# A change to a kernel

A Trainium2 kernel in raw Bass. Each change is traced through the code before it is run; then its result is given, and at the end why.

## The inputs

From the reference program:

~~~python
D_MODEL = 1024
BATCH = 1
SEQ = 512
DEPTH = 1
GRID_W = 64
HEAD_DIM = 64
A_HEADS = D_MODEL // (2 * HEAD_DIM)
A_KV_HEADS = A_HEADS // 4
A_WINDOW = 128
A_BLOCK = 128
B_HEADS = D_MODEL // (2 * HEAD_DIM)
B_KH_MAX = 8
B_KW = 16
D_FF = 4 * D_MODEL
EPS = 1e-6
A_WIDTH = A_HEADS * HEAD_DIM
A_KV_WIDTH = A_KV_HEADS * HEAD_DIM
B_WIDTH = B_HEADS * HEAD_DIM
IN_WIDTH = A_WIDTH + 2 * A_KV_WIDTH + 3 * B_WIDTH + 2 * D_MODEL
DEPTH_2 = 2
N_HEADS = D_MODEL // 128
QK_NOPE_DIM = 64
QK_ROPE_DIM = 32
QK_HEAD_DIM = QK_NOPE_DIM + QK_ROPE_DIM
V_HEAD_DIM = 64
ATTN_WIDTH = N_HEADS * V_HEAD_DIM
Q_LORA_RANK = D_MODEL // 4
KV_LORA_RANK = D_MODEL // 4
ROPE_THETA = 10000.0
Q_BLOCK = 128
FOURIER_WIDTH = D_MODEL // 2
FOURIER_GROUP_DIM = 128
N_FOURIER_GROUPS = FOURIER_WIDTH // FOURIER_GROUP_DIM
N_BRANCHES = 2
NORM_EPS = 1e-6
IN_WIDTH_2 = (Q_LORA_RANK + KV_LORA_RANK + QK_ROPE_DIM + ATTN_WIDTH
            + 2 * FOURIER_WIDTH + N_BRANCHES * D_MODEL)
def setup_inputs(seed=0):
    out = dict(first_inputs(seed))
    for name, value in second_inputs(seed + 1).items():
        if name != "x":
            out[name + "_2"] = value
    return out
def setup_inputs(seed=0):
    import zlib
    import numpy as np
    out = dict(_drawn_inputs(seed))
    spreads = {}
    factors = {'norm_mix': 8.0,
     'b_gate': 8.0,
     'sink': 8.0,
     'rpb': 6.852,
     'norm_mlp': 3.139,
     'norm_final': 2.822,
     'norm_g_2': 4.31,
     'q_latent_g_2': 8.0,
     'kv_latent_g_2': 8.0,
     'w_uq_2': 3.374,
     'q_head_g_2': 8.0,
     'k_head_g_2': 8.0,
     'b_merge_2': 8.0}
    for name, (base, spread) in spreads.items():
        noise = np.random.default_rng([zlib.crc32(name.encode()), seed]).standard_normal(out[name].shape)
        drawn = base * np.exp(spread * noise) if base else spread * noise
        out[name] = __import__('jax').numpy.asarray(drawn.astype(out[name].dtype))
    for name, factor in factors.items():
        out[name] = (out[name] * factor).astype(out[name].dtype)
    return out
~~~

## The kernel

This version passes the check below. Parts that the changes do not touch are left out, as marked.

~~~python
from contextlib import ExitStack
import numpy as np
import concourse.bass as bass
from concourse import mybir
F32 = mybir.dt.float32
F32R = mybir.dt.float32r
ALU = mybir.AluOpType
ACT = mybir.ActivationFunctionType
AX_X = mybir.AxisListType.X
P = 128
SEQ = 512
D = 1024
KT = D // P
TT = SEQ // P
HEADS = 8
HD = 64
HALF = HEADS // 2
# ... lines 18 to 20 left out
QK = 96
NOPE = 64
ROPE = 32
# ... lines 24 to 29 left out
SCOL = 256
GB = 4
# ... lines 32 to 40 left out
B_KEYS = (slice(0, 2), slice(1, 3), slice(2, 4), slice(3, None, -3))
# ... lines 42 to 59 left out
S_A, S_B, S_N2, S_NF, S_L, SL = 2, 34, 66, 68, 69, 36
U_A, U_B, U_L, UL = 0, 32, 64, 32
AHEAD = 3
# ... lines 63 to 69 stand in the diff
X_AT = ((0, 1, 2), (3, 4, 5), (6, 7), ())
PAR_DMAS = 6 + LAYERS * 9
class Num:
    def __init__(self, k, *terms):
        self.k, self.terms = k, tuple(t for t in terms if not isinstance(t[0], int))
        self.k += sum(t[0] * t[1] for t in terms if isinstance(t[0], int))
    def __add__(self, n):
        return Num(self.k + n, *self.terms)
    def __sub__(self, n):
        return self + (-n)
    def __mod__(self, m):
        assert all(per % m == 0 for _, per in self.terms)
        return self.k % m
    def __floordiv__(self, m):
        assert all(per % m == 0 for _, per in self.terms)
        return Num(self.k // m, *((r, per // m) for r, per in self.terms))
    def __mul__(self, m):
        return Num(self.k * m, *((r, per * m) for r, per in self.terms))
    def due(self):
        return self.k > 0
    def value(self):
        v = self.k
        for r, per in self.terms:
            v = r * per + v
        return v
# ... lines 95 to 98 left out
        K = Core()
        K.a, K.out = a, out
# ... lines 101 to 117 left out
def allocate(nc, ctx, K):
# ... lines 119 to 122 left out
    K.lp_all = sb("lp_all", [P, LAYERS, LP_N], F32)
    K.r4 = sb("r4", [P, TT], F32)
    K.v4 = sb("v4", [P, TT], F32)
    K.d4 = sb("d4", [P, TT], F32)
    K.lat_v = sb("lat_v", [P, 2 * TT], F32)
    K.lat_d = sb("lat_d", [P, 2 * TT], F32)
    K.lat_r = sb("lat_r", [P, 2 * TT], F32)
    K.nm = sb("nm", [P, 4], F32)
    raw0 = (nc.sbuf_base + 31) // 32 * 32
    assert raw0 % 2048 == 0
    K.raw = sb("raw", [P, 2, SLAB], F32)
    K.w = sb("w", [P, 2, 2, SLAB], F32R)
    K.x = sb("x", [P, KT, SEQ], F32)
    K.gx = sb("gx", [P, 2, KT, SEQ], F32R)
    K.rstd = sb("rstd", [P, SEQ], F32)
    K.sumsq = sb("sumsq", [P, SEQ], F32)
    K.sq = sb("sq", [P, 2, SEQ], F32)
    K.t = sb("t", [P, 3, SEQ], F32)
    p0 = nc.sbuf_base
# ... lines 142 to 145 left out
    K.ident = sb("ident", [P, P], F32)
    K.ones = sb("ones", [P, P], F32)
    K.rope = sb("rope", [P, TT, ROPE], F32)
    K.head_gain = sb("head_gain", [P, 2, 4], F32)
    K.lp = sb("lp", [P, LP_N], F32)
    K.hs = sb("hs", [P, 2, TT * HEADS], F32)
    K.hd_ = sb("hd_", [P, 2, TT * HEADS], F32)
    K.hr = sb("hr", [P, 2, TT * HEADS], F32)
    K.gains = sb("gains", [P, 4, KT], F32)
    K.norm_all = sb("norm_all", [P, LAYERS + 1, KT], F32)
    K.norm_next = sb("norm_next", [P, KT], F32)
    K.bg = sb("bg", [P, 2 * KT], F32)
    K.sink = sb("sink", [P, HEADS], F32)
    K.den = sb("den", [P, 4], F32)
    K.rden = sb("rden", [P, 4], F32)
    K.prior = sb("prior", [P, TT], F32)
    K.prior2 = sb("prior2", [P, TT], F32)
    K.zeros = sb("zeros", [P, 1], F32)
    K.spare = sb("spare", [P, 1], F32)
    K.unused = sb("unused", [P, 1], F32)
    def at(name, kb, shape, dt, start=None):
        off = (a0 if start is None else start) + kb * 1024
        return nc.alloc_sbuf_tensor_at(name, shape, dt, offset=int(off))
    pt0 = at("pt0", 0, [P, 2, TT, 2, P], F32R, p0)
    K.pt = {"L": [pt0, at("pt1_l", 0, [P, 2, TT, 2, P], F32R, raw0)]}
    K.pt["A"] = K.pt["B"] = [pt0, at("pt1", 0, [P, 2, TT, 2, P], F32R, raw0 + SLAB * 4)]
    K.hsq = at("hsq", 0, [P, 2, HEADS * QK], F32, p0)
    K.sraw = at("sraw", 0, [P, SCOL + SEQ], F32, p0)
    K.outside = at("outside", 6, [P, TAB // P], F32, p0)
    K.rt = at("rt", 6, [P, 2, 2 * P], F32, p0)
    K.qa = at("qa", 0, [P, 2, HALF, SEQ], F32R)
    K.qsa = at("qsa", 0, [P, 2, HALF, SEQ], F32R)
    K.ka = at("ka", 16, [P, 2, SEQ], F32R)
    K.ka1 = at("ka1", 0, [P, 2, SEQ], F32R, raw0)
    K.va = at("va", 20, [P, 2, TT, P], F32R)
    K.qb = at("qb", 24, [P, 2, HALF, SEQ], F32R)
    K.qsb = at("qsb", 24, [P, 2, HALF, SEQ], F32R)
    K.kvb = at("kvb", 40, [P, 2 * 2 * HALF * SEQ], F32R)
    K.kb1 = K.w[:, 0, :, :].rearrange("p h (t s) -> p h t s", t=HALF)
    n = 2 * HALF * SEQ
    K.kb = K.kvb[:, 0:n].rearrange("p (h t s) -> p h t s", h=2, t=HALF)
    K.vb = K.kvb[:, n:2 * n].rearrange("p (h t s) -> p h t s", h=2, t=TT)
    K.big = K.kvb[:, :].rearrange("p (h t s) -> p h t s", h=2, t=KT)
    K.biasa = at("biasa", 74, [P, 2, 3 * P], F32)
    K.biasb = at("biasb", 77, [P, 2, 3, KH * WINDOW], F32)
    K.sig1 = at("sig1", 74, [P, 4, SEQ], F32)
    K.sumsq_f = at("sumsq_f", 0, [P, SEQ], F32)
    K.sq_f = at("sq_f", 2, [P, 2, SEQ], F32)
    K.xin = at("xin", 24, [P, TT, D], F32)
    K.xout = at("xout", 0, [P, TT, D], F32)
    K.v = at("v", 0, [P, 2, TT, SEQ], F32R)
    K.vp = at("vp", 0, [P, TT, HEADS, 2, HD], F32R)
    K.qk = at("qk", 16, [P, 2, TT, HEADS * QK], F32)
    K.ab = at("ab", 40, [P, 2, 2, TT, SCOL], F32R)
    K.qkh = K.ab[:, :, :, :, :].rearrange("p r h t s -> p (r h t s)").rearrange(
        "p (r q h s) -> p r q h s", r=2, q=2, h=2)
    K.u = at("u", 56, [P, 2, 4, SEQ], F32R)
    K.kpe = at("kpe", 78, [P, SEQ], F32)
    K.z = at("z", 72, [P, 4, SEQ], F32)
    K.sw = at("sw", 80, [P, 2, SCOL], F32R)
    K.alt = at("alt", 82, [P, SEQ], F32R)
    K.sig2 = at("sig2", 16, [P, 4, SEQ], F32)
# ... lines 208 to 213 stand in the diff
    K.S = [ctx.enter_context(nc.psum_tensor(f"S{i}", [P, 512], F32)) for i in range(2)]
    K.T = [ctx.enter_context(nc.psum_tensor(f"T{i}", [P, 512], F32)) for i in range(2)]
    K.tabs = [nc.dram_tensor(f"bias_table{i}", (TAB,), F32).ap() for i in range(2)]
    K.rows = nc.dram_tensor("bias_rows", (3 * BLOCK * BIAS_ROWS * WINDOW,), F32).ap()
    K.x_in = [semaphore(f"x_in{i}") for i in range(4)]
    K.qa_in = [semaphore(f"qa_in{i}") for i in range(4)]
    K.qa_used = semaphore("qa_used")
    K.gain_full = semaphore("gain_full")
    K.gain0_ok = semaphore("gain0_ok")
    K.ident_in = semaphore("ident_in")
    K.gain_in = semaphore("gain_in")
    K.par_in = semaphore("par_in")
    K.ones_ok = semaphore("ones_ok")
    K.zero_ok = semaphore("zero_ok")
    K.tab_filled = semaphore("tab_filled")
    K.tab_in = semaphore("tab_in")
    K.w_hi = semaphore("w_hi")
    K.w_lo = semaphore("w_lo")
    K.group_in = semaphore("group_in")
    K.group_hi = semaphore("group_hi")
    K.group_lo = semaphore("group_lo")
    K.fold_ok = semaphore("fold_ok")
    K.va_full = semaphore("va_full")
    K.ka1_in = semaphore("ka1_in")
    K.ka_in = semaphore("ka_in")
    K.kb1_in = semaphore("kb1_in")
    K.kb_in = semaphore("kb_in")
    K.pt_zero = semaphore("pt_zero")
    K.tile_full = semaphore("tile_full")
    K.tile_out = semaphore("tile_out")
    K.split_hi = semaphore("split_hi")
    K.split_lo = semaphore("split_lo")
    K.s_full = semaphore("s_full")
    K.s_taken = semaphore("s_taken")
    K.sq_ok = semaphore("sq_ok")
    K.sum_ok = semaphore("sum_ok")
    K.gx_hi = semaphore("gx_hi")
    K.gx_lo = semaphore("gx_lo")
    K.stat_sqrt = semaphore("stat_sqrt")
    K.prior_ok = semaphore("prior_ok")
    K.prior_diag = semaphore("prior_diag")
    K.prior_full = semaphore("prior_full")
    K.prior_taken = semaphore("prior_taken")
    K.gain_ok = semaphore("gain_ok")
    K.next_ok = semaphore("next_ok")
    K.stat_rec = semaphore("stat_rec")
    K.stat_diag = semaphore("stat_diag")
    K.x_gain = semaphore("x_gain")
    K.x_fin = semaphore("x_fin")
    K.exp_ok = semaphore("exp_ok")
# ... lines 264 to 355 left out
class Heads:
    def __init__(self, K, kind, layer=0):
# ... lines 358 to 364 left out
        self.f0 = Num(F_L + 40, (layer, FL)) if kind == "L" else None
        self.K = K
    def where(self, n):
        h, i = n // TT % HEADS, n % TT
        lo, hi = {"A": (max(0, i - 1), min(TT, i + 2)), "B": B_CHUNKS[i], "L": (0, TT)}[self.at(n)]
        return h // 2, h % 2, i, lo, hi
    def at(self, n):
        return self.kind[n // (HEADS * TT)]
# ... lines 373 to 381 stand in the diff
        return self.u0 // 2 + m + 1
    def last_of(self, n):
        return (n - 6) // TT if n >= 6 and n % TT == 2 else None
    def turned(self, n):
        h = n // TT + 2
        return h if self.kind == "L" and n % TT == TT - 1 and h < HEADS else None
# ... lines 388 to 391 left out
    def first(self, n):
        return 1 if self.at(n) == "A" else 0
# ... lines 394 to 401 left out
def program_sync(nc, sp, K):
# ... lines 403 to 599 left out
    for t in range(TT):
        sp.wait_ge(K.tile_out, g_end + 2 * t + 2)
        sp.dma_start(os_[:, t, :], K.xout[:, t, :]).then_inc(K.out_done, 16)
    sp.wait_ge(K.out_done, 16 * TT)
def program_pool(nc, pool, K):
    nc.gpsimd.memset(K.outside[:, :], MASKED).then_inc(K.zero_ok, 1)
    nc.gpsimd.memset(K.ones[:, :], 1.0).then_inc(K.ones_ok, 1)
    def sums(norm):
        for k in range(1, KT):
# ... lines 609 to 611 left out
            nc.gpsimd.tensor_tensor(K.sumsq[:, :], K.sumsq[:, :], K.sq[:, k % 2, :], ALU.add).then_inc(K.sum_ok, 1)
    def probabilities(A):
        for n in range(A.total):
            _, _, _, lo, hi = A.where(n)
            c = slice(A.first(n), A.first(n) + (hi - lo) * P)
            pool.wait_ge(K.rden_ok, (A.u0 + n + 1).value())
            p = K.t[:, n % 3, c]
            nc.gpsimd.tensor_tensor(p, p, K.rden[:, n % 4:n % 4 + 1].broadcast_to([P, (hi - lo) * P]),
# ... lines 620 to 625 stand in the diff
                clear_a()
            if A.at(n) == "B":
# ... lines 628 to 638 left out
    def scaled_x(k):
        pool.wait_ge(K.prior_taken, 1)
        pool.wait_ge(K.x_gain, k + 1)
        nc.gpsimd.tensor_tensor(K.x[:, k, :], K.x[:, k, :], K.sumsq[:, :], ALU.mult).then_inc(K.x_fin, 1)
    def mixed(sig, h0, g0):
        for m in range(2):
            pool.wait_ge(K.tile_out, (g0 + 4 + 2 * m + 2).value())
# ... lines 646 to 655 left out
    def rotate(l, q, i):
# ... lines 657 to 665 left out
        if r.due():
            pool.wait_ge(K.rope_ok, r.value())
        nc.gpsimd.tensor_tensor(ra, x1, sin, ALU.mult).then_inc(K.rope_ok, 1)
        nc.gpsimd.tensor_tensor(rb, x2, sin, ALU.mult).then_inc(K.rope_ok, 1)
        nc.gpsimd.tensor_tensor(x1, x1, cos, ALU.mult).then_inc(K.rope_ok, 1)
        nc.gpsimd.tensor_tensor(x2, x2, cos, ALU.mult).then_inc(K.rope_ok, 1)
        pool.wait_ge(K.rope_ok, (r + 4).value())
        nc.gpsimd.tensor_tensor(x1, x1, rb, ALU.subtract).then_inc(K.rope_ok, 1)
        nc.gpsimd.tensor_tensor(x2, x2, ra, ALU.add).then_inc(K.rope_ok, 1)
    def key_scaled(l, h):
        if h == 0:
            pool.wait_ge(K.head_scaled, l + 1)
            pool.wait_ge(K.rope_ok, 24 * (l + 1))
        v = K.qk[:, 1, :, h * QK:(h + 1) * QK]
        r = K.hr[:, 1, :].rearrange("p (t h) -> p t h", t=TT)[:, :, h:h + 1]
        nc.gpsimd.tensor_tensor(v, v, r.broadcast_to([P, TT, QK]), ALU.mult).then_inc(K.key_ok, 1)
    def z_summed(l, t):
        for e in range(2):
# ... lines 684 to 691 stand in the diff
        c = slice(i * n, (i + 1) * n)
        if i == 0:
            pool.wait_ge(K.w_hi, (j + 1 + QA_MORE).value())
        if i == TT - 1:
            pool.wait_ge(K.w_lo, (j + QA_MORE).value())
            pool.wait_ge(K.low_ok, (TT - 1) * (l + 1))
        nc.gpsimd.tensor_tensor(K.w[:, s, 1, c], K.raw[:, s, c], K.w[:, s, 0, c].bitcast(F32),
                                ALU.subtract).then_inc(K.w_lo if i == TT - 1 else K.low_ok, 1)
    def silu_f(l, t):
        pool.wait_ge(K.sig_ok, (sig_num(l, t) + 1).value())
        nc.gpsimd.tensor_tensor(K.z[:, t, :], K.z[:, t, :], sig_f(K, t), ALU.mult).then_inc(K.pool_ok, 1)
# ... lines 703 to 716 left out
    for l in range(LAYERS):
        for i, (one, two) in enumerate(((K.sq[:, 0, :], K.sq[:, 1, :]), (K.hsq[:, 0, 0:SEQ], K.hsq[:, 1, 0:SEQ]))):
# ... lines 719 to 723 left out
            rotate(l, q, 1)
        for t in range(4):
# ... lines 726 to 734 stand in the diff
                z_summed(l, HALF - 1)
            pool.wait_ge(K.sig_ok, (sig_num(l, 4 + t) + 1).value())
            nc.gpsimd.tensor_tensor(K.sq[:, t % 2, :], K.sq[:, t % 2, :], K.t[:, t % 3, :],
                                    ALU.mult).then_inc(K.pool_ok, 1)
            pool.wait_ge(K.pool_ok, Num(4 + 2 * t + 1, (l, 12)).value())
            if t in (0, HALF - 1):
                pool.wait_ge(K.z_sum, l * HALF + (HALF - 1 if t == 0 else HALF))
            nc.gpsimd.tensor_tensor(K.t[:, t % 3, :], K.sq[:, t % 2, :], K.z[:, t, :],
                                    ALU.mult).then_inc(K.pool_ok, 1)
# ... lines 744 to 752 left out
def program_act(nc, act, K):
# ... lines 754 to 761 left out
    def load_table(function):
        nc.scalar.activation(K.unused[:, :], K.ident[:, 0:1], function)
# ... lines 764 to 776 left out
    def final_tile(k, ready):
        act.wait_ge(K.tile_out, ready.value())
# ... lines 779 to 785 left out
        nc.scalar.activation(K.gx[:, 0, k, :], K.x[:, k, :], ACT.Copy,
# ... lines 787 to 790 left out
    def hi(dst, src):
        nc.scalar.activation(dst, src, ACT.Copy).then_inc(K.split_hi, 1)
    def qk_hi(A, h):
        for q in range(2):
# ... lines 795 to 801 stand in the diff
            width = A.first(n) + (hi_ - lo) * P
            act.wait_ge(K.s_taken, (S + n + 1).value())
            if (U + n - 2).due():
                act.wait_ge(K.trans_full, (U + n - 2).value())
            nc.scalar.activation(K.t[:, n % 3, 0:width], K.sq[:, n % 2, 0:width], ACT.Exp, bias=K.nm[:, n % 4:n % 4 + 1],
                                 scale=-1.0, accum_out=K.den[:, n % 4:n % 4 + 1]).then_inc(K.exp_ok, 1)
        def out_hi(h):
            act.wait_ge(K.pv_done, A.pairs(2 * h + 1).value())
            t, e = h % HEADS // 2, h % 2
            r = slice(e * HD, (e + 1) * HD)
            q = K.qa if A.at(h * TT) == "A" else K.qb
            nc.scalar.activation(A.rows(h, q[r, 0, t, :]), A.in_order(h, K.G[A.g_out(h) % GB][r, :]),
                                 ACT.Copy).then_inc(K.y_hi, 1)
        def half_out(h):
            act.wait_ge(K.pv_done, A.pairs(2 * h + 1).value())
            moved = 2 * 16 * (A.layer * HALF + h // 2)
            if moved:
# ... lines 819 to 834 stand in the diff
                (half_out if A.kind == "L" else out_hi)(A.last_of(n))
            if n + 2 < A.total and (n or meanwhile is None):
                exps(n + 2)
# ... lines 838 to 840 left out
            if A.pairs(m - 2).due():
                act.wait_ge(K.pv_done, A.pairs(m - 2).value())
            nc.scalar.activation(K.pt[A.at(n)][m % 2][:, 0, lo:hi_, e, :],
                                 K.T[(U + n) % 2][:, 0:(hi_ - lo) * P].rearrange("p (k c) -> p k c", c=P),
                                 ACT.Copy).then_inc(K.pt_hi, 1)
# ... lines 846 to 935 left out
    for l in range(LAYERS):
# ... lines 937 to 963 left out
        for i in range(4):
            if i < 2:
                split(j + 6 + i, f + 20 + 2 * i)
            for k in range(2 * i, 2 * i + 2):
                if k == 5:
                    split(j + 9, f + 26, cut=dft_part)
                for n in HEAD_SQUARES[k]:
                    q, t = divmod(n, TT)
                    act.wait_ge(K.tile_out, (g + (4, 12)[q] + 2 * t + 2).value())
# ... lines 973 to 978 left out
                if i < 2:
                    for m in {0: (), TT - 1: (TT - 2, TT - 1)}.get(k, (k - 1,)):
# ... lines 981 to 983 left out
                        hi(K.u[:, 0, m, :], K.sq[:, m % 2, :])
                else:
                    act.wait_ge(K.tile_out, (g + 20 + k + 1).value())
                    act.wait_ge(K.split_lo, (h + 12 + TT).value())
                    sigmoid(sig_f(K, k - 4), K.z[:, k - 4, :])
# ... lines 989 to 998 stand in the diff
                for half in range(2):
                    act.wait_ge(K.tile_full, (f + gi + 1).value())
                    c = ab_columns(half)
                    nc.scalar.activation(K.ab[:, grp % 2, 0, 2 * half:2 * half + 2, c],
# ... lines 1003 to 1022 stand in the diff
        for i in range(2):
            split(j + 11 + i, f + 56 + 2 * i)
            for t in range(2 * i, 2 * i + 2):
                act.wait_ge(K.pool_ok, Num(4 + 2 * t - 2, (l, 12)).value())
                act.wait_ge(K.tile_out, (g + 64 + t + 1).value())
                sigmoid(K.sq[:, t % 2, :], K.t[:, t % 3, :])
# ... lines 1029 to 1043 left out
def program_vector(nc, dve, K):
# ... lines 1045 to 1057 left out
    def lo_gain(dst, src, gain, hi, done):
        nc.vector.scalar_tensor_tensor(out=dst, in0=src, scalar=gain, in1=hi.bitcast(F32), op0=ALU.mult,
                                       op1=ALU.subtract).then_inc(done, 1)
# ... lines 1061 to 1065 left out
    def psum(g):
        return K.G[g % GB]
    def normed(dst, g, f, scale=1.0, to=("",)):
        full(f)
        places = zip(in_places(to, dst, psum(g)[:, :]), in_places(to, dst, K.rstd[:, :]))
        for (dst, src), (_, rstd) in places:
            if to[0] == "vb":
                part = nc.vector.tensor_tensor(dst, src, rstd, ALU.mult)
# ... lines 1074 to 1102 left out
    def layer_stat(l, s, meanwhile):
# ... lines 1104 to 1111 left out
        nc.vector.tensor_tensor(K.prior2[:, :], K.prior[:, :], K.prior[:, :], ALU.mult).then_inc(K.prior_ok, 1)
        dve.wait_ge(K.s_full, (s + 1).value())
        dve.wait_ge(K.prior_ok, Num(2, (l, 4)).value())
        nc.vector.scalar_tensor_tensor(out=K.v4[:, :], in0=K.S[s % 2][:, 0:TT], scalar=1.0 / D, in1=K.prior2[:, :],
                                       op0=ALU.mult, op1=ALU.mult).then_inc(K.s_taken, 1)
# ... lines 1117 to 1121 left out
        nc.vector.tensor_tensor(K.r4[:, :], K.r4[:, :], K.prior[:, :], ALU.mult).then_inc(K.prior_ok, 1)
        dve.wait_ge(K.prior_ok, Num(4, (l, 4)).value())
        spread(s)
        dve.wait_ge(K.prior_full, 1)
        nc.vector.tensor_copy(K.sumsq[:, :], K.T[1][:, :]).then_inc(K.prior_taken, 1)
    def qk_lo(A, h):
        for q in range(2):
# ... lines 1129 to 1135 stand in the diff
            h, kind = n // TT % HEADS, A.at(n)
            t, e, i, b0, b1 = A.where(n)
            c = slice(A.first(n), A.first(n) + (b1 - b0) * P)
            first, scale = 3.0e38, -1.0
            if (U + n - 1).due():
                dve.wait_ge(K.exp_ok, (U + n - 1).value())
            if kind == "A":
# ... lines 1143 to 1146 left out
                first = K.sink[:, head:head + 1]
# ... lines 1148 to 1158 left out
        def rden(n):
            c = slice(n % 4, n % 4 + 1)
            dve.wait_ge(K.exp_ok, (U + n + 1).value())
            nc.vector.reciprocal(K.rden[:, c], K.den[:, c]).then_inc(K.rden_ok, 1)
        def out(h):
# ... lines 1164 to 1168 left out
            nc.vector.tensor_tensor(A.rows(h, q[r, 1, t, :]), A.in_order(h, psum(g)[r, :]),
                                    A.rows(h, q[r, 0, t, :]).bitcast(F32), ALU.subtract).then_inc(K.tile_out, 1)
# ... lines 1171 to 1176 left out
                                    K.pt[A.at(n)][m % 2][:, 0, b0:b1, e, :].bitcast(F32), ALU.subtract).then_inc(K.pt_lo, 1)
        if A.kind == "L":
# ... lines 1179 to 1195 stand in the diff
                scores(n + AHEAD)
            if A.kind != "L" and A.last_of(n) is not None:
                out(A.last_of(n))
            if n + 2 < total:
                rden(n + 2)
            low(n)
        if A.kind != "L":
# ... lines 1203 to 1231 left out
    def in_lo(k):
        _, _, form, to = IN_TILES[k]
        src = K.T[turns(k) % 2][:, :] if form == "turn" else in_src(K, k)
        if form == "q":
            dve.wait_ge(K.split_hi, H_IN + k + 1)
            for high, low, of in in_halves(K, to, src):
                part = nc.vector.tensor_tensor(low, of, high.bitcast(F32), ALU.subtract)
# ... lines 1239 to 1317 left out
    for l in range(LAYERS):
# ... lines 1319 to 1397 left out
        for i in range(4):
# ... lines 1399 to 1402 left out
            for k in range(2 * i, 2 * i + 2):
# ... lines 1404 to 1408 left out
                if k == HEAD_ROOT - 1:
                    dve.wait_ge(K.head_red, Num(2 * TT, (l, 2 * TT)).value())
                    nc.vector.tensor_scalar(K.hs[:, :, :], K.hs[:, :, :], 1.0 / QK, EPS, ALU.mult, ALU.add).then_inc(K.head_v, 1)
# ... lines 1412 to 1428 left out
                if k == HEAD_ROOT:
                    head_roots()
# ... lines 1431 to 1437 stand in the diff
            nc.vector.tensor_copy(y[:, 0::half], of[:, 0:half + 1:half]).then_inc(K.tile_out, 1)
        gi, ab, heads = 28, 0, Heads(K, "L", l)
        for stage, grp in FOURIER:
            if stage == "dim":
                for half in range(2):
                    ab += 1
                    c = ab_columns(half)
                    part = K.ab[:, grp % 2, :, 2 * half:2 * half + 2, c]
                    dve.wait_ge(K.ab_hi, Num(ab, (l, 8)).value())
                    nc.vector.tensor_tensor(part[:, 1], psum(g + gi)[:, :].rearrange("p (t c) -> p t c", t=2)[:, :, c],
                                            part[:, 0].bitcast(F32), ALU.subtract).then_inc(K.tile_out, 1)
                    gi += 1
                if grp >= 2:
# ... lines 1451 to 1466 stand in the diff
        for i in range(2):
            split(j + 11 + i)
# ... lines 1469 to 1493 left out
def program_pe(nc, pe, K):
    def product(bank, pairs, stop_sem):
        for i, (lhs, rhs) in enumerate(pairs):
            mm = nc.tensor.matmul(bank, lhs, rhs, start=(i == 0), stop=(i == len(pairs) - 1))
        if stop_sem is not None:
            mm.then_inc(stop_sem, 1)
    def bank(g):
        if (g - GB + 1).due():
            pe.wait_ge(K.tile_out, (g - GB + 1).value())
        return K.G[g % GB]
    def fm(g, w, x, kts=KT, ready=None):
        b = bank(g)
        for k in range(kts):
            if ready is not None:
                ready(k)
            for i, (p, q) in enumerate(PASSES):
                mm = nc.tensor.matmul(b[:, :], w(p, k), x(q, k), start=(k == i == 0),
                                      stop=(k == kts - 1 and i == len(PASSES) - 1))
        mm.then_inc(K.tile_full, 1)
    def slab_ready(j):
        pe.wait_ge(K.w_lo, (j + 1 + QA_MORE).value())
# ... lines 1515 to 1527 left out
    def stat_sum(norm, s, sums=K.sumsq):
# ... lines 1529 to 1531 left out
        for t in range(TT):
            mm = nc.tensor.matmul(K.S[s % 2][:, t:t + 1], sums[:, t * P:(t + 1) * P], K.ones[:, 0:1],
# ... lines 1534 to 1540 left out
    def turn(A, h):
        pe.wait_ge(K.key_ok, HEADS * A.layer + h + 1)
        for q in range(2):
            b = bank(A.g_qk(h) + q)
            for t in range(TT):
                mm = nc.tensor.transpose(b[0:QK, t * P:(t + 1) * P], K.qk[:, q, t, h * QK:(h + 1) * QK], K.ident[:, :])
            mm.then_inc(K.tile_full, 1)
    def attention(A, meanwhile=None):
        U, S = A.u0, A.s0
        total = A.total
        def scores(n):
            t, e, i, b0, b1 = A.where(n)
            h, kind = n // TT % HEADS, A.at(n)
            r = slice(e * HD, (e + 1) * HD)
            w = (b1 - b0) * P
            qs = slice(i * P, (i + 1) * P)
# ... lines 1557 to 1564 left out
            if kind == "A":
                keys = K.ka if e else K.ka1
                pairs = [(K.qsa[:, e, t, qs], keys[:, q, b0 * P:b1 * P]) for q in range(2)]
            elif kind == "B":
                keys = K.kb if e else K.kb1
                pairs = [(K.qsb[:, e, t, qs], blocks_of(keys[:, q, t, :])[:, B_KEYS[i]]) for q in range(2)]
            else:
                if i == 0:
                    pe.wait_ge(K.tile_out, (A.g_qk(h) + 2).value())
                pairs = [(K.qkh[0:QK, h % 2, 0, p, qs], K.qkh[0:QK, h % 2, 1, q, :]) for p, q in PASSES]
            dst = K.S[(S + n) % 2][:, 0:w]
            if kind == "B":
                dst = dst.rearrange("p (o r c) -> p o r c", r=KH, c=BLOCK)
            product(dst, pairs, K.s_full)
        def transposes(n):
            _, _, _, b0, b1 = A.where(n)
# ... lines 1581 to 1583 left out
            for k in range(b1 - b0):
                c = A.first(n) + k * P
                mm = nc.tensor.transpose(K.T[(U + n) % 2][:, k * P:(k + 1) * P], K.t[:, n % 3, c:c + P], K.ident[:, :])
            mm.then_inc(K.trans_full, 1)
        def values(m):
# ... lines 1589 to 1594 left out
            kind, cleared = A.at(2 * m), m - HEADS * TT // 2
# ... lines 1596 to 1599 left out
            if kind == "L":
                for k in range(TT):
                    for q in range(2):
                        mm = nc.tensor.matmul(out[:, :, :], K.vp[:, k, h, :, :].rearrange("p r c -> p (r c)"),
                                              K.pt[kind][m % 2][:, q, k, :, :], start=(k == q == 0), stop=(k == TT - 1 and q == 1))
                mm.then_inc(K.pv_done, 1)
                return
            for i, k in enumerate(range(a0, b1)):
                for p, q in PASSES:
                    v = {"A": lambda: K.va[:, p, k, :], "B": lambda: K.vb[:, p, (k + m % 2) % TT, t * P:(t + 1) * P]}[kind]()
                    mm = nc.tensor.matmul(out[:, :, :], v, K.pt[kind][m % 2][:, q, k, :, :], start=(i == p == q == 0),
                                          stop=(k == b1 - 1 and (p, q) == PASSES[-1]))
# ... lines 1612 to 1620 stand in the diff
            if n + AHEAD < total:
                scores(n + AHEAD)
            transposes(n)
            if n >= 3 and n % 2 == 1:
                values(n // 2 - 1)
            if A.turned(n + 1) is not None:
                turn(A, A.turned(n + 1))
# ... lines 1628 to 1645 left out
    def x_turned(k):
# ... lines 1647 to 1649 left out
        for t in range(TT):
            mm = nc.tensor.transpose(x_bank(K, k)[:, t * P:(t + 1) * P], K.xin[:, t, k * P:(k + 1) * P], K.ident[:, :])
        mm.then_inc(K.tile_full, 1)
    def qa_part(k, t):
# ... lines 1654 to 1656 left out
        for i, (p, q) in enumerate(PASSES):
            mm = nc.tensor.matmul(K.G[t][:, :], w[:, p, k % HALF, t, :], gx(q, k), start=(k == i == 0),
# ... lines 1659 to 1715 left out
    for l in range(LAYERS):
# ... lines 1717 to 1738 left out
        for i, sums in enumerate((K.sq[:, 0, :], K.hsq[:, 0, 0:SEQ])):
            for t in range(TT):
                mm = nc.tensor.matmul(K.S[(s + 3) % 2][:, i * TT + t:i * TT + t + 1], sums[:, t * P:(t + 1) * P],
                                      K.ones[:, 0:1], start=True, stop=True)
        mm.then_inc(K.s_full, 1)
        pe.wait_ge(K.split_lo, (h + 4).value())
        for i, n in enumerate((HEADS * QK // 2, SEQ)):
            slab_ready(j + 3 + i)
            w = K.w[:, (j + 3 + i) % 2, :, 0:4 * n].rearrange("p h (k c) -> p h k c", k=2)
            for t in range(TT):
                for half in range(2):
                    b = bank(g + 4 + 8 * i + 2 * t + half)
                    pairs = [(K.u[:, p, 2 * i + k, t * P:(t + 1) * P], w[:, q, k, half * n:(half + 1) * n])
# ... lines 1752 to 1754 left out
                    product(b[:, 0:n], pairs, K.tile_full)
            if i == 0:
                for t in range(TT):
                    mm = nc.tensor.transpose(K.T[0][:, t * ROPE:(t + 1) * ROPE], K.kpe[0:ROPE, t * P:(t + 1) * P],
                                             K.ident[0:ROPE, 0:ROPE])
                mm.then_inc(K.kpe_full, 1)
# ... lines 1761 to 1766 stand in the diff
                pe.wait_ge(K.split_lo, (h + 12 + grp + 1).value())
                for half in range(2):
                    b = bank(g + gi)
                    for i, t in enumerate((2 * half, 2 * half + 1)):
                        pairs = [(K.u[:, p, grp, t * P:(t + 1) * P], K.sw[:, q, 0:SCOL]) for p, q in PASSES]
                        product(b[:, i * SCOL:(i + 1) * SCOL], pairs, K.tile_full if i else None)
                    gi += 1
# ... lines 1774 to 1796 stand in the diff
        def branches_ready():
            pe.wait_ge(K.split_lo, (h + 24).value())
# ... lines 1799 to 1803 left out
    for k in range(2 * TT):
        b = bank(g + k)
        pe.wait_ge(K.tile_out, (g if k % 2 else g - KT // 2).value())
        for i in range(KT // 2):
            kt = (k % 2) * (KT // 2) + i
            mm = nc.tensor.transpose(b[:, i * P:(i + 1) * P], K.x[:, kt, (k // 2) * P:(k // 2 + 1) * P], K.ident[:, :])
        mm.then_inc(K.tile_full, 1)
def ab_columns(half):
    return slice(0, SCOL) if half else slice(0, P)
def whole(ap):
    return ap
def dft_part(ap):
    return ap.rearrange("p (k n) -> p k n", k=TT)[:, :, 0:SEQ // 2 + 2]
def out_halves(K, t):
# ... lines 1818 to 1820 left out
def fourier_tile(grp, at="dim"):
    n = 28
    for stage, of in FOURIER:
        n += 1 if stage == "seq" else 2
        if (stage, of) == (at, grp):
            return n
# ... lines 1827 to 1863 left out
~~~

## The check

Each version is built for the chip and then run in the instruction-level simulator with its race detector on. The run must end, and the outputs must be finite and agree with the reference within bounds. A version can fail by a data race, a semaphore race, a deadlock, NaN or inf, wrong values, a read of memory that it has not written, or a refusal by the build. The simulator fills memory that was never written with NaN and refuses most reads of bytes that still belong to an earlier tile.

## Change 1, to the kernel above

~~~diff
--- before.py
+++ after.py
@@ -63,7 +63,8 @@
 LP_MERGE, LP_LAT, LP_HEAD = 0, 2 * KT, 2 * KT + 4
 LP_N = LP_HEAD + 2 * QK
 PASSES = ((0, 0), (0, 1), (1, 0))
-FOURIER = (("dim", 0), ("dim", 1), ("seq", 0), ("dim", 2), ("seq", 1), ("dim", 3), ("seq", 2), ("turn", 0), ("seq", 3))
+FOURIER = (("dim", 0), ("dim", 1), ("seq", 0), ("dim", 2), ("seq", 1), ("turn", 0), ("dim", 3), ("seq", 2), ("seq", 3))
+BRANCH_AT = {5: 2, 9: 3}
 HEAD_SQUARES = ((0, 1), (2, 3), (4, 5), (6, 7), (), (), (), ())
 HEAD_ROOT = 4
 SUM_AT = (14, 22, 30)
@@ -208,6 +209,8 @@
     K.m2 = at("m2", 24, [P, 2, KT, SEQ], F32R)
     K.halves = at("halves", 0, [P, 2, SEQ], F32, raw0 + SLAB * 4)
     K.z_low = at("z_low", 4, [P, 2, SEQ], F32, raw0 + SLAB * 4)
+    K.odd = at("odd", 0, [P, 2, SEQ // 2], F32, raw0)
+    K.unfolded = at("unfolded", 2, [P, 2, SEQ], F32, raw0)
     K.last_halves = at("last_halves", 24, [P, 2, SEQ], F32)
     K.last_z_low = at("last_z_low", 28, [P, SEQ], F32)
     K.G = [ctx.enter_context(nc.psum_tensor(f"G{i}", [P, 512], F32)) for i in range(GB)]
@@ -373,9 +376,9 @@
     def g_out(self, h):
         return self.g0 + (h if self.kind != "L" else (6 + 3 * h if h < HEADS - 2 else 2 * HEADS + h))
     def g_qk(self, h):
-        return self.g0 + (3 * h - 1 if h < 2 else 4 + 3 * (h - 2))
+        return self.g0 + (6 * h - 4 if h < 2 else 4 + 3 * (h - 2))
     def f_qk(self, h, q):
-        return self.f0 + (2 * h if h else -1) + q + 1
+        return self.f0 + (2 * h if h else -4) + q + 1
     def split(self, h, q):
         return self.qk0 + 2 * h + q + 1
     def pairs(self, m):
@@ -620,6 +623,8 @@
                                     ALU.mult).then_inc(K.probs_ok, 1)
             if A.kind == "L" and n % TT == 1 and n // TT + 2 < HEADS:
                 key_scaled(A.layer, n // TT + 2)
+            if A.kind == "L" and n == 1:
+                fourier_gated(A.layer, TT - 1)
             if A.kind == "L" and n in SUM_AT:
                 z_summed(A.layer, SUM_AT.index(n))
             if A.at(n) == "A" and n == 1:
@@ -684,8 +689,10 @@
             pool.wait_ge(K.z_in[e], 2 * 16 * (l * HALF + t + 1))
         nc.gpsimd.tensor_tensor(K.z[:, t, :], K.z[:, t, :], out_halves(K, t)[1], ALU.add).then_inc(K.z_sum, 1)
     def fourier_gated(l, grp):
+        if grp == 0:
+            pool.wait_ge(K.pool_ok, Num(4, (l, 12)).value())
         pool.wait_ge(K.tile_out, Num(G_L + fourier_tile(grp, "seq"), (l, GL)).value())
-        nc.gpsimd.tensor_tensor(K.z[:, grp, :], K.t[:, (grp + 2) % 3, :], K.z[:, grp, :], ALU.mult).then_inc(K.fz_ok, 1)
+        nc.gpsimd.tensor_tensor(K.z[:, grp, :], K.unfolded[:, grp % 2, :], K.z[:, grp, :], ALU.mult).then_inc(K.fz_ok, 1)
     def slab_low(l, i):
         j = Num(J_L + 10, (l, JL))
         s, n = j % 2, SLAB // TT
@@ -726,9 +733,10 @@
             silu_f(l, t)
             if t % 2:
                 key_scaled(l, t // 2)
-        for grp in range(TT):
+        for grp in range(TT - 1):
             fourier_gated(l, grp)
-            slab_low(l, grp)
+            for i in range(2 * grp, 2 * grp + 2) if grp < 2 else ():
+                slab_low(l, i)
         probabilities(Heads(K, "L", l))
         for t in range(HALF):
             if t == 2:
@@ -795,7 +803,7 @@
             act.wait_ge(K.tile_full, A.f_qk(h, q).value())
             nc.scalar.activation(K.qkh[0:QK, h % 2, q, 0, :], K.G[(A.g_qk(h) + q) % GB][0:QK, :], ACT.Copy,
                                  scale=1.0 if q else K.head_gain[0:QK, 0, A.layer:A.layer + 1]).then_inc(K.qk_hi, 1)
-    def attention(A, meanwhile=None, first=None):
+    def attention(A, meanwhile=None, first=None, branch=None):
         U, S = A.u0, A.s0
         def exps(n):
             _, _, _, lo, hi_ = A.where(n)
@@ -819,16 +827,17 @@
                 act.wait_ge(K.z_in[h % 2], moved)
             nc.scalar.activation(out_halves(K, h // 2)[0][:, h % 2, :], K.G[A.g_out(h) % GB][:, :], ACT.Copy).then_inc(K.tile_out, 1)
         exps(0)
+        exps(1)
         if A.kind == "L":
+            first()
             qk_hi(A, 1)
-        exps(1)
-        if first is not None:
-            first()
         if meanwhile is not None:
             exps(2)
         for n in range(A.total):
             if n == 1 and meanwhile is not None:
                 meanwhile()
+            if A.kind == "L" and n in BRANCH_AT:
+                branch(BRANCH_AT[n])
             if A.turned(n) is not None:
                 qk_hi(A, A.turned(n))
             if A.last_of(n) is not None:
@@ -989,10 +998,15 @@
         def fourier_hi(grp):
             act.wait_ge(K.fz_ok, Num(grp + 1, (l, TT)).value())
             hi(K.u[:, 0, grp, :], K.z[:, grp, :])
+        def odd_part(grp):
+            n = fourier_tile(grp, "seq")
+            act.wait_ge(K.tile_full, (f + n).value())
+            if grp >= 2:
+                act.wait_ge(K.tile_out, (g + fourier_tile(grp - 2, "seq")).value())
+            nc.scalar.activation(K.odd[:, grp % 2, :], K.G[(g + n - 1) % GB][:, SEQ // 2:SEQ],
+                                 ACT.Copy).then_inc(K.fq_ok, 1)
         gi, heads = 28, Heads(K, "L", l)
         for stage, grp in FOURIER:
-            if (stage, grp) == ("seq", 2):
-                load_table(ACT.Exp)
             if (stage, grp) == ("seq", 0):
                 split(j + 10, f + 28)
             if stage == "dim":
@@ -1003,20 +1017,17 @@
                                          K.G[(g + gi) % GB][:, :].rearrange("p (t c) -> p t c", t=2)[:, :, c],
                                          ACT.Copy).then_inc(K.ab_hi, 1)
                     gi += 1
+                if grp == 3:
+                    load_table(ACT.Exp)
                 if grp >= 2:
                     fourier_hi(grp - 2)
             elif stage == "turn":
                 qk_hi(heads, grp)
-                fourier_hi(2)
                 gi += 2
-            else:
-                if grp == 0:
-                    act.wait_ge(K.pool_ok, Num(4, (l, 12)).value())
-                act.wait_ge(K.tile_full, (f + gi + 1).value())
-                nc.scalar.activation(K.sq[:, grp % 2, 0:SEQ // 2], K.G[(g + gi) % GB][:, SEQ // 2:SEQ],
-                                     ACT.Copy).then_inc(K.fq_ok, 1)
+            elif grp < TT - 1:
+                odd_part(grp)
                 gi += 1
-        attention(heads, first=lambda: fourier_hi(3))
+        attention(heads, first=lambda: odd_part(TT - 1), branch=fourier_hi)
         def branch_hi(t):
             act.wait_ge(K.pool_ok, Num(4 + 2 * t + 2, (l, 12)).value())
             hi(K.v[:, 0, t, :], K.t[:, t % 3, :])
@@ -1129,7 +1140,7 @@
             dve.wait_ge(K.qk_hi, A.split(h, q).value())
             lo_gain(K.qkh[0:QK, h % 2, q, 1, :], psum(A.g_qk(h) + q)[0:QK, :],
                     1.0 if q else K.head_gain[0:QK, 0, A.layer:A.layer + 1], K.qkh[0:QK, h % 2, q, 0, :], K.tile_out)
-    def attention(A, first=None, second=None, third=None):
+    def attention(A, first=None, second=None, third=None, branch=None):
         U, S = A.u0, A.s0
         total = A.total
         def scores(n):
@@ -1179,17 +1190,21 @@
             dve.wait_ge(K.head_scaled, A.scaled.value())
         for n in range(AHEAD):
             if n == 2 and A.kind == "L":
+                rden(n - 1)
+                second()
                 qk_lo(A, 1)
             scores(n)
-            if n:
+            if n and (n == 1 or A.kind != "L"):
                 rden(n - 1)
             if n == 0 and first is not None:
                 first()
-        if second is not None:
+        if A.kind != "L":
             second()
         for n in range(total):
             if n == 2 and third is not None:
                 third()
+            if A.kind == "L" and n in BRANCH_AT:
+                branch(BRANCH_AT[n])
             if A.turned(n) is not None:
                 qk_lo(A, A.turned(n))
             if n + AHEAD < total:
@@ -1431,7 +1446,9 @@
         def branch_lo(grp):
             lo(K.u[:, 1, grp, :], K.z[:, grp, :], K.u[:, 0, grp, :], h + 16 + grp)
         def unfold(grp, of):
-            y, q, half = K.t[:, (grp + 2) % 3, :], K.sq[:, grp % 2, :], SEQ // 2
+            y, q, half = K.unfolded[:, grp % 2, :], K.odd[:, grp % 2, :], SEQ // 2
+            if grp >= 2:
+                dve.wait_ge(K.fz_ok, Num(grp - 1, (l, TT)).value())
             dve.wait_ge(K.fq_ok, Num(grp + 1, (l, TT)).value())
             nc.vector.tensor_tensor(y[:, 1:half], of[:, 1:half], q[:, 1:half], ALU.add)
             nc.vector.tensor_tensor(y[:, :half:-1], of[:, 1:half], q[:, 1:half], ALU.subtract)
@@ -1451,16 +1468,11 @@
                     branch_lo(grp - 2)
             elif stage == "turn":
                 qk_lo(heads, grp)
-                branch_lo(2)
                 gi += 2
-            else:
-                dve.wait_ge(K.pool_ok, Num(4, (l, 12)).value())
-                if grp == 3:
-                    dve.wait_ge(K.fz_ok, Num(1, (l, TT)).value())
+            elif grp < TT - 1:
                 unfold(grp, psum(g + gi)[:, :])
                 gi += 1
-        dve.wait_ge(K.tile_out, (g + gi).value())
-        attention(heads, second=lambda: branch_lo(3))
+        attention(heads, second=lambda: unfold(TT - 1, psum(g + gi)[:, :]), branch=branch_lo)
         def za_lo(t):
             lo(K.v[:, 1, t, :], K.t[:, t % 3, :], K.v[:, 0, t, :], h + 20 + t)
         dve.wait_ge(K.w_lo, (j + 11 + QA_MORE).value())
@@ -1612,9 +1624,8 @@
             mm.then_inc(K.pv_done, 1)
         scores(0)
         scores(1)
-        if meanwhile is not None:
-            meanwhile(scores)
-        else:
+        meanwhile(scores)
+        if A.kind == "L":
             turn(A, 1)
             scores(2)
         for n in range(total):
@@ -1761,6 +1772,21 @@
         for k in range(8):
             slab_ready(j + 5 + k // 2)
             fm(g + 20 + k, wcol(j + 5 + k // 2, k % 2), gx)
+        def along_sequence(grp, tile):
+            b = bank(tile)
+            pe.wait_ge(K.tile_out, (g + fourier_tile(grp)).value())
+            slab_ready(j + 9)
+            w = K.w[:, (j + 9) % 2, :, :].rearrange("p h (k c) -> p h k c", k=TT)
+            half, last = SEQ // 2, K.ab[:, grp % 2, :, TT // 2, 0:P]
+            nc.tensor.matmul(b[:, :], last[:, 0], K.alt[:, :], start=True, stop=False)
+            nc.tensor.matmul(b[:, 0:half + 2], last[:, 1], K.alt[:, 0:half + 2], start=False, stop=False)
+            for t in range(TT):
+                even = t < TT // 2
+                c, dst = (slice(0, half + 2), b[:, 0:half + 2]) if even else (slice(0, half), b[:, half:SEQ])
+                for i, (p, q) in enumerate(PASSES):
+                    mm = nc.tensor.matmul(dst, K.ab[:, grp % 2, p, t, t // 2 * P:(t // 2 + 1) * P], w[:, q, t, c],
+                                          start=False, stop=(t == TT - 1 and i == len(PASSES) - 1))
+            mm.then_inc(K.tile_full, 1)
         gi, heads = 28, Heads(K, "L", l)
         for stage, grp in FOURIER:
             if stage == "dim":
@@ -1774,23 +1800,10 @@
             elif stage == "turn":
                 turn(heads, grp)
                 gi += 2
-            else:
-                b = bank(g + gi)
-                pe.wait_ge(K.tile_out, (g + fourier_tile(grp)).value())
-                slab_ready(j + 9)
-                w = K.w[:, (j + 9) % 2, :, :].rearrange("p h (k c) -> p h k c", k=TT)
-                half, last = SEQ // 2, K.ab[:, grp % 2, :, TT // 2, 0:P]
-                nc.tensor.matmul(b[:, :], last[:, 0], K.alt[:, :], start=True, stop=False)
-                nc.tensor.matmul(b[:, 0:half + 2], last[:, 1], K.alt[:, 0:half + 2], start=False, stop=False)
-                for t in range(TT):
-                    even = t < TT // 2
-                    c, dst = (slice(0, half + 2), b[:, 0:half + 2]) if even else (slice(0, half), b[:, half:SEQ])
-                    for i, (p, q) in enumerate(PASSES):
-                        mm = nc.tensor.matmul(dst, K.ab[:, grp % 2, p, t, t // 2 * P:(t // 2 + 1) * P], w[:, q, t, c],
-                                              start=False, stop=(t == TT - 1 and i == len(PASSES) - 1))
-                mm.then_inc(K.tile_full, 1)
+            elif grp < TT - 1:
+                along_sequence(grp, g + gi)
                 gi += 1
-        attention(heads)
+        attention(heads, lambda scores: along_sequence(TT - 1, g + gi))
         for k in range(4):
             slab_ready(j + 10 + k // 2)
             fm(g + 64 + k, wcol(j + 10 + k // 2, k % 2), gx)
~~~

### Trace

Step 1, the hunks in order.
- FOURIER: ("turn", 0) moves from after ("seq", 2) to between ("seq", 1) and ("dim", 3). BRANCH_AT is new.
- allocate: `K.odd` takes raw0 + 0..2 KiB and `K.unfolded` takes raw0 + 2..6 KiB.
- Heads: `g_qk` and `f_qk` change for h = 0.
- Pool: `fourier_gated(3)` moves to n == 1 of the probabilities. It now reads `K.unfolded`, with a new `pool_ok` wait at grp 0. `slab_low` runs two trips per group for groups 0 and 1.
- ACT: exps(1), first and qk_hi(1) are reordered. Branches 2 and 3 are taken at n = 5 and 9. `odd_part` writes `K.odd`, and the Exp table load moves to dim 3.
- DVE: rden(0), rden(1), unfold(3) and qk_lo(1) are reordered. Unfold uses the new buffers and `fz_ok` waits, and branch_lo moves inside attention.
- PE: `along_sequence` becomes a function, and group 3 runs inside attention before turn(1).

Step 2, tile numbers. From gi = 28 the new order gives dim 0: 28, 29; dim 1: 30, 31; seq 0: 32; dim 2: 33, 34; seq 1: 35; turn 0: 36, 37; dim 3: 38, 39; seq 2: 40; seq 3: 41. In the old order turn 0 was 39, 40 and `g_qk(0)` = g0 - 1, so g0 is G_L + 40. The new `6 * h - 4` gives g0 - 4 = 36 for h = 0 and g0 + 2 = 42 for h = 1. `f_qk(0, q)` = F_L + 40 - 4 + q + 1 = F_L + 37 + q, which is the count after tile 36 + q. `f_qk(1, q)` = F_L + 43 + q matches tile 42. The numbers agree.

Step 3, the new buffers. `K.odd` is 2 * 256 * 4 = 2048 bytes and `K.unfolded` is 2 * 512 * 4 = 4096 bytes, so they do not meet each other. Both lie in raw slot 0 and under `pt1_l`. Does unfold(3) clash with `pt1_l`? Its first write is `pt_hi` for n = 2, behind the transposes of n = 2, which need the Pool probabilities of n = 2. Pool issues those after `fourier_gated(3)` at n == 1, and that gate waits for unfold(3). `K.odd` slot 1 is read by the same unfold(3). This closes, taking completion within Pool for one core's partitions.
Whether slab j + 10 sits in raw slot 0 depends on J_L, whose value is left out; nothing is concluded from it.

Step 4, reuse of the two slots. For grp 2, `odd_part` waits `tile_out` at fourier_tile(0, "seq") = 33, the end of unfold(0). Unfold(2) waits `fz_ok` 1, so gate 0 has read `K.unfolded[:, 0]`. For grp 3 the counts are 36 and 2. Both waits cover the previous reader.

Step 5, the removed `pool_ok` waits. Could DVE write `K.sq` in scores(0), or ACT write `K.t` in exps(0), before Pool finished its silu products? Unfold(2) waits `fz_ok` 1, which Pool posts after `pool_ok` 4, and scores(0) comes later on DVE. ACT's exps waits `s_taken`. The new Pool wait before gate 0 also orders `K.z`. The line `dve.wait_ge(K.fz_ok, Num(grp - 1, (l, TT)).value())` restores the order.

Step 6, who else owns the memory that turn 0 writes? `K.ab` is [P, 2, 2, TT, SCOL]: each first index holds 2 * 4 * 256 = 2048 elements. `K.qkh` is the same storage seen as "p r q h s" with r = q = h = 2 and s = 512, again 2048 elements per r. So `qkh[:, 0]` is exactly `ab[:, 0]` on its partitions 0..95. The allocation lines of both are unchanged.
`qk_hi(heads, 0)` writes `K.qkh[0:QK, 0, q, 0, :]` and `qk_lo` writes `K.qkh[0:QK, 0, q, 1, :]`.

Step 7, the lifetime of `ab[:, 0]` in the two orders. Groups 0 and 2 use `grp % 2` = 0. In the old order dim 2 filled it, seq 2 read it, and only then turn 0 overwrote it; seq 3 used index 1, and turn(1) followed seq 3. In the new order dim 2 fills it at tiles 33 and 34, turn 0 overwrites it at 36 and 37, and seq 2 reads it at tile 40. Dim 3 writes index 1 only, so nothing refills group 2. Seq 2 therefore takes query and key pieces on partitions 0..95 in place of the DFT products.

Step 8, is the overwrite at least ordered with the read? PE at seq 2 has these waits:
- `bank(tile)` for 40 waits `tile_out` >= g + 40 - 4 + 1 = g + 37.
- `pe.wait_ge(K.tile_out, (g + fourier_tile(grp)).value())` is g + 35.
- `slab_ready(j + 9)` concerns the DFT slab.
- Before them, dim 3 waited `tile_out` 35 and 36 for its banks, plus `split_lo` h + 16 for an input group split earlier.

DVE posts tile_out 37 with `qk_lo` q = 0 and 38 with q = 1. The q = 1 low write fills elements 1536..2047 of the slot, which are `ab[:, 0, 1, 2:4, :]`. Seq 2 reads `K.ab[:, 0, p, t, ...]` for p = 1, t = 2 and 3. No printed wait on PE reaches 38 before that read, so it is unordered with the DVE write.
The ACT write of q = 1, hi, covers elements 1024..1535 = `ab[:, 0, 1, 0:2, :]`. The completion of `qk_lo` q = 0 needs only the q = 0 hi count, so this write is unordered with PE as well. `last[:, 1]` at t = 2 also falls in the DVE range. Queues of different engines are ordered only by semaphores, as the Trainium skill's architecture page states.

Step 9, would timing hide it? Dim 3 runs many matmuls between turn 0 and seq 2, so the write probably lands first in time. A detector that follows semaphore order still sees an unordered pair. If it lands first, seq 2 uses foreign data, and the Fourier branch of group 2 is wrong.

Step 10, the remaining places. PE's scores(0) reads `qkh[:, 0]` intact, because nothing writes index 0 after turn 0. `turn(A, 0)` waits `key_ok` 1, which Pool posts at silu t = 1, so there is no cycle. `fourier_hi(1)` at dim 3 waits `fz_ok` 2, which follows unfold(1) at seq 1. Unfold(3) waits ACT's `odd_part(3)`, which runs after exps(0) and exps(1); those need scores 0 and 1 on DVE, and both are issued before unfold(3). `fourier_hi(2)` and `fourier_hi(3)` at n = 5 and 9 need gates issued by Pool no later than n = 1. No deadlock is found.

Step 11, weighing. Moving turn 0 ahead of seq 2 destroys a live buffer through the alias `K.qkh` / `K.ab`. On every schedule the q = 1 writes by ACT and DVE are unordered with PE's seq 2 read, since PE waits for 37 and not 38. The detector should meet this during the run, before outputs are compared; wrong values are the second consequence. The forecast is a data race on `K.ab[:, 0]`.

Verdict before the run: it fails with a data race (chance of passing: 3 in 100).

### Result

The version failed with a data race.

~~~text
RaceCondition: Single-core race (core 0)
WRITE(ab_74) without proper synchronization with prior op READ(ab_74) which is DVE instruction #724, but this WRITE is only synchronized with DVE instructions through #723.
Prior Instruction I-4740 : DVE TensorTensor wait:S[ab_hi]>=5 out=[dt.float32r@ab_74_set+1024:[[4096, 128], [256, 2], [1, 128]]] in=[dt.float32@G3_set:[[512, 128], [256, 2], [1, 128]], dt.float32@ab_74_set:[[4096, 128], [256, 2], [1, 128]]] op=AluOpType.subtract  update:S[tile_out]++1
Current Instruction I-2382 : ACT Activation wait:S[tile_full]>=167 out=[dt.float32r@ab_74_set:[[4096, 96], [1, 512]]] in=[dt.float32@G2_set:[[512, 96], [1, 512]], 0, dt.float32@head_gain_set:[[8, 96], [1, 1]], 0] func=ActivationFunctionType.Copy  update:S[qk_hi]++1
~~~

## Trying a fix

Step 7 found it: `K.qkh[:, 0]` is live `ab[:, 0]`. The message's ACT I-2382 is `qk_hi` q = 0 of turn 0, tile 36 in G2; DVE #724 is dim 2's first low subtraction (`ab_hi` 5). Both slots stay busy until seq 2 ends, so turn 0 must follow it.

~~~diff
--- before.py
+++ after.py
@@ -64,5 +64,5 @@
 LP_N = LP_HEAD + 2 * QK
 PASSES = ((0, 0), (0, 1), (1, 0))
-FOURIER = (("dim", 0), ("dim", 1), ("seq", 0), ("dim", 2), ("seq", 1), ("turn", 0), ("dim", 3), ("seq", 2), ("seq", 3))
+FOURIER = (("dim", 0), ("dim", 1), ("seq", 0), ("dim", 2), ("seq", 1), ("dim", 3), ("seq", 2), ("turn", 0), ("seq", 3))
 BRANCH_AT = {5: 2, 9: 3}
 HEAD_SQUARES = ((0, 1), (2, 3), (4, 5), (6, 7), (), (), (), ())
@@ -377,7 +377,7 @@
         return self.g0 + (h if self.kind != "L" else (6 + 3 * h if h < HEADS - 2 else 2 * HEADS + h))
     def g_qk(self, h):
-        return self.g0 + (6 * h - 4 if h < 2 else 4 + 3 * (h - 2))
+        return self.g0 + (3 * h - 1 if h < 2 else 4 + 3 * (h - 2))
     def f_qk(self, h, q):
-        return self.f0 + (2 * h if h else -4) + q + 1
+        return self.f0 + (2 * h if h else -1) + q + 1
     def split(self, h, q):
         return self.qk0 + 2 * h + q + 1
~~~

Seq 2 becomes tile 38, turn 0 takes 39 and 40, seq 3 stays 41 inside attention. Seq 2 waits for `tile_out` 35 before PE posts turn 0's `tile_full`, so ACT's write follows dim 2's reads and seq 2. The new buffers, late branches and slab trips stay. The remaining risk is the unprinted J_L: if slab j + 10 used raw slot 0, `K.odd` and `K.unfolded` would spoil it; the reuse of slot 0 as `pt1_l` leaves this open. Chance of passing: 77 in 100.

The patched version passed the check.

The pass bears out that turn 0's early writes into group 2's slot were the fault; no chip ran the patched version. The patch cures the fault, giving up only turn 0's place before dim 3. "Both slots stay busy until seq 2 ends" is false: `ab[:, 1]` is free between seq 1 and dim 3. It could not hold turn 0's pieces all the same, since dim 3 would overwrite them before scores(0). Storage apart from `K.ab` could keep turn 0's early place. The pass shows no slab spoiled by `K.odd` or `K.unfolded` in the simulator; the printed lines alone do not prove it, because the value of J_L is left out.

## Why change 1 failed

The deciding rule is in the code: two names share bytes, and the semaphore counts do not order them. Before the change turn 0 was tile 39: its bank wait was g + 36, and PE had already read group 2 in seq 2. A chip would be harmed: even with the reported read done, turn 0's q = 0 pieces overwrite group 2's data before seq 2 reads it. That value effect is not run.

The trace in hindsight. Steps 6 and 7 decided it. The pair reported is a different one from steps 8 and 11: ACT's q = 0 high write against DVE's dim 2 read, with g + 33 inherited through PE's bank wait for tile 36 against g + 34 needed. The trace tested only PE's later seq 2 read and named the q = 1 writes. Those counts (37 against 38) recount correctly, but that pair was not reported.

Step 10 is false in "nothing writes index 0 after turn 0": heads 2, 4 and 6 write it, first at n = 3. The value overwrite of step 7 is absent from the patched version. Step 3 left J_L open, a left-out line; the patched version keeps `odd` and `unfolded` in the same place and passes.

To carry over. When a reordering moves a write through one name ahead of the last use of an aliasing name, list each reader of the shared bytes, low-part subtractions included. Compare the count each posts with the counts that the writer waits for or inherits through other engines' waits, here PE's bank wait.
